# A change to a kernel

A Trainium2 kernel in raw Bass. Each change is traced through the code before it is run; then its result is given, and at the end why.

## The inputs

From the reference program:

~~~python
D_MODEL = 1024
BATCH = 1
SEQ = 256
DEPTH = 2
POOL_GROUPS = 4
POOL_GROUP_DIM = 128
POOL_WIDTH = POOL_GROUPS * POOL_GROUP_DIM
POOL_WINDOWS = (2, 4, 8, 16)
LRU_HEADS = 10
LRU_HEAD_DIM = 128
LRU_WIDTH = LRU_HEADS * LRU_HEAD_DIM
CONV_WIDTH = 4
LRU_C = 8.0
D_FF = 2816
EPS = 1e-6
IN_WIDTH = POOL_WIDTH + 2 * LRU_WIDTH + 2 * D_MODEL
GRID_W = 64
CTX_LEN = 256
N_MIXERS = 2
RMS_EPS = 1e-6
RW_HEAD = 64
RW_WIDTH = D_MODEL
RW_HEADS = RW_WIDTH // RW_HEAD
W_LORA = 64
A_LORA = 64
RW_IN_COLS = 4 * RW_WIDTH + 2 * (W_LORA + A_LORA)
RW_MIX_COLS = 3 * RW_WIDTH + 2 * (W_LORA + A_LORA)
GN_EPS = 64e-5
DA_HEADS = 8
DA_HEAD = 64
DA_VHEAD = 2 * DA_HEAD
DA_QW = DA_HEADS * 2 * DA_HEAD
DA_VW = DA_HEADS * DA_VHEAD
DA_GW = DA_VW
DA_IN_COLS = 2 * DA_QW + DA_VW + DA_GW
SUBLN_EPS = 1e-5
ROPE_THETA = 10000.0
ROPE_FREQS = DA_HEAD // 4
Q_BLOCK = 128
N_A = (DEPTH + 1) // 2
N_B = DEPTH // 2
_drawn_inputs = setup_inputs
def setup_inputs(seed=0):
    out = dict(first_inputs(seed))
    for name, value in second_inputs(seed + 1).items():
        if name != "x":
            out[name + "_2"] = value
    return out
def setup_inputs(seed=0):
    import zlib
    import numpy as np
    out = dict(_drawn_inputs(seed))
    spreads = {}
    factors = {'norm_ffn1': 4.375,
     'norm_mix': 3.768,
     'pool_b': 6.376,
     'conv_b': 3.109,
     'lru_b_a': 8.0,
     'lru_b_x': 8.0,
     'norm_ffn2': 5.512,
     'final_norm': 2.673,
     'norm_g_2': 6.323,
     'rw_w2_2': 64.0,
     'rw_a0_2': 6.805,
     'rw_a2_2': 7.511,
     'rw_ka_2': 2.861,
     'rw_gn_g_2': 64.0,
     'rw_gn_b_2': 64.0,
     'da_qn_2': 64.0,
     'da_kn_2': 64.0,
     'da_lam_2': 5.321,
     'da_subln_2': 64.0,
     'rw_kk_2': 8.0}
    for name, (base, spread) in spreads.items():
        noise = np.random.default_rng([zlib.crc32(name.encode()), seed]).standard_normal(out[name].shape)
        drawn = base * np.exp(spread * noise) if base else spread * noise
        out[name] = jnp.asarray(drawn.astype(out[name].dtype))
    for name, factor in factors.items():
        out[name] = (out[name] * factor).astype(out[name].dtype)
    return out
~~~

## The kernel

This version passes the check below. Parts that the changes do not touch are left out, as marked.

~~~python
import math
import numpy as np
import concourse.bass as bass
from concourse import mybir
F32 = mybir.dt.float32
ALU = mybir.AluOpType
ACT = mybir.ActivationFunctionType
AX_X = mybir.AxisListType.X
P = 128
D = 1024
DC = D // P
T = 256
EPS = 1e-6
LAYERS = 2
# ... lines 15 to 22 left out
SLOT_TILES = 16
RING = 5
BANKS = 8
def slots_of(tiles):
    return -(-tiles // (SLOT_TILES * RING)) * RING
MIXER_TILES = (PG + 2 * LH + 2 * DC) * DC + 2 * LH + PG + PG * DC + LH * DC + DC * DC
MIXER_PAD = -MIXER_TILES % SLOT_TILES
FIRST_TILES = 2 * 3 * FC * DC + MIXER_TILES + MIXER_PAD
FIRST_SLOTS = -(-LAYERS * FIRST_TILES // SLOT_TILES)
# ... lines 32 to 40 left out
PAIRS = D // (2 * HEAD)
# ... lines 42 to 53 left out
DA_HEADS = 8
GRID_W = 64
ROPE_FREQS = HEAD // 4
# ... lines 57 to 67 left out
LOADS_BEFORE_A = FIRST_SLOTS
SECOND_A_FROM = FIRST_SLOTS % RING
# ... lines 70 to 72 left out
RING_AT_REST = RING + LOADS_BEFORE_B
def part_left(ring_slot):
    return RING + LOADS_BEFORE_A + ring_slot - SECOND_A_FROM + 1
FIRST_PAIR_PARTS_LEFT = part_left(SECOND_A_FROM + SECOND_A_SLOTS - 3)
LAST_PART_LEFT = part_left(SECOND_A_FROM + SECOND_A_SLOTS - 5)
def landed_before(ring_part):
    return len(range(ring_part, LOADS_BEFORE_B, RING)) - (ring_part < RING_SHIFT)
def constants():
# ... lines 81 to 101 left out
    place = np.where((f // (2 * ROPE_FREQS) == 0)[:, None], (t // GRID_W)[None], (t % GRID_W)[None])
    angle = (place.astype(np.float32) * freq.astype(np.float32)[:, None]).astype(np.float32)
# ... lines 104 to 109 left out
    table.update(rope_turn=np.kron(np.eye(2), turn), rope_cos=np.tile(np.cos(angle), (2, 1)),
                 rope_sin=np.tile(np.sin(angle), (2, 1)))
# ... lines 112 to 123 left out
def down_plan():
    plan = []
    for i in range(DOWN_SLOTS):
        units = {}
        for place in range(QUADS):
            unit, pair = divmod(i * QUADS + place, DOWN_PAIRS)
            units.setdefault(unit, []).append((place, pair))
# ... lines 131 to 134 left out
class Order:
    def __init__(self, after=None, follow=None, **lanes):
# ... lines 137 to 140 left out
        self.place, self.taken_by = {}, {}
# ... lines 142 to 145 left out
    def add(self, name, by, lane="main"):
        self.lane_place[name] = lane, len(self.in_lane[lane])
        self.in_lane[lane].append(name)
        self.count[by] += 1
        self.taken_by[name] = by, self.count[by]
        self.place[name] = len(self.names)
        self.names.append(name)
    def take_earlier(self, name, passed):
        by, n = self.taken_by[name]
        self.taken_by[name] = by, n - len(passed)
        for one in passed:
            by, n = self.taken_by[one]
            self.taken_by[one] = by, n + 1
    def bank(self, name):
        lane, place = self.lane_place[name]
        return self.banks[lane][place % len(self.banks[lane])]
    def full(self, name):
        return self.full0 + self.place[name] + 1
    def taken(self, name):
        by, n = self.taken_by[name]
        return self.taken0[by] + n
    def one_round_before(self, name):
        lane, place = self.lane_place[name]
        names, banks = self.in_lane[lane], len(self.banks[lane])
        if place < banks:
# ... lines 171 to 174 left out
        else:
            name = names[place - banks]
# ... lines 177 to 241 left out
RKV_UNITS = 3 * DC // 2
# ... lines 243 to 245 left out
def second_a_order():
    o = Order(FIRST, follow={"late": "main", "side": "main"}, main=(0, 1, 2, 5, 6, 7), late=(), side=())
# ... lines 248 to 250 left out
    for u in range(RKV_UNITS):
# ... lines 252 to 258 left out
    for lane, banks in (("late", (0, 1, 2, 5)), ("side", (6, 7))):
        o.banks[lane] = sorted(banks, key=lambda bank: len(left) - 1 - left[::-1].index(bank))
    for m in range(3 * DC, 4 * DC):
        if m < 3 * DC + 2:
            kind = "wa"[m - 3 * DC]
            o.add((kind, 0, 0), "act", "side")
            o.add((kind, 0, 1), "act", "side")
        o.add(("rw_in", m), "act", "late")
        if m == 3 * DC + 1:
            o.add(("kk_norm", 0), "dve", "side")
# ... lines 269 to 273 left out
def scan_tiles(q, place):
    pair, g = divmod(q, GROUPS)
    inside, ahead, behind = 0 <= pair < PAIRS, pair + 1 < PAIRS, pair >= 1
# ... lines 277 to 285 stand in the diff
            names += [("bonus", pair, "dve")]
        if g == 3 and behind:
            names += [("o_norm", pair - 1, "dve")]
    if place == "end":
        if g == 0 and ahead:
            names += [("a", pair + 1, 0, "act"), ("a", pair + 1, 1, "act")]
        if g == 1 and behind:
            names += [("o_mean", pair - 1, "dve")]
        if g == 2 and behind:
            names += [("o_var", pair - 1, "act")]
        if g == 3 and pair + 2 < PAIRS:
            names += [("w", pair + 2, 0, "act"), ("w", pair + 2, 1, "act")]
# ... lines 298 to 303 stand in the diff
                o.add(tuple(name), by)
    return o
SCAN = scan_order()
ITEMS = tuple(("k", h) for h in range(DA_HEADS)) + tuple(("q", h) for h in range(DA_HEADS))
HALVES = 2 * DA_HEADS
def second_b_order():
# ... lines 310 to 314 left out
    for i, item in enumerate(ITEMS):
        o.add(item, "act")
        if i >= 1:
            o.add(("mean_square", i - 1), "act")
        if i >= 2:
# ... lines 320 to 325 stand in the diff
    o.add(("lam",), "act")
    o.add(("v_turned", 0), "act")
    for i in range(HALVES):
        o.add(("scores", i, 0), "act")
        o.add(("scores", i, 1), "act")
        if i >= 1:
            o.add(("probs_turned", i - 1), "act")
# ... lines 333 to 347 stand in the diff
    for i in range(1, HALVES):
        behind = [("probs_turned", i - 1)] + ([("v_turned", i // 2)] if i % 2 == 0 else [])
# ... lines 350 to 352 left out
SECOND_B = second_b_order()
class Semaphores:
    def __init__(self, nc):
        new = nc.alloc_semaphore
        self.first_half_landed = new("first_half_landed")
        self.slot_landed = [new(f"slot_landed_{r}") for r in range(RING)]
        self.bank_full = new("bank_full")
        self.slot_used = new("slot_used")
# ... lines 361 to 365 left out
        self.act_taken = new("act_taken")
        self.dve_chain = new("dve_chain")
# ... lines 368 to 410 left out
        self.lora_zeroed = new("lora_zeroed")
        self.lora_in = new("lora_in")
# ... lines 413 to 421 left out
        self.first_backward_ready = new("first_backward_ready")
# ... lines 423 to 438 left out
        self.g_ready = new("g_ready")
# ... lines 440 to 485 left out
class PeStream:
    def __init__(self, nc, pe, ring, psum, s):
        self.nc, self.pe, self.ring, self.psum, self.s = nc, pe, ring, psum, s
# ... lines 489 to 494 left out
    def wait_for_slot(self, slot):
        self.pe.wait_ge(self.s.slot_landed[slot % RING], (self.landed(slot % RING) + slot // RING + 1) * 16)
# ... lines 497 to 504 left out
    def product(self, name, moving, n=T, ready=None, out=None, last=True, amid=None):
        out = self.bank(name, n) if out is None else out
        for kc, rhs in enumerate(moving):
# ... lines 508 to 514 left out
            mm = self.nc.tensor.matmul(out, self.ring[:, slot % RING, i * P:(i + 1) * P], rhs,
# ... lines 516 to 518 left out
            elif self.to_release:
                mm.then_inc(self.s.slot_used, self.to_release)
# ... lines 521 to 525 left out
    def piece(self, out, rhs, start, stop):
# ... lines 527 to 529 left out
        mm = self.nc.tensor.matmul(out, self.ring[:, slot % RING, i * P:(i + 1) * P], rhs, start=start, stop=stop)
# ... lines 531 to 537 left out
    def finish(self, slots):
# ... lines 539 to 542 left out
        if left:
            self.pe.drain().then_inc(self.s.slot_used, left)
        self.to_release = 0
def build(nc, weights, ada_in, x_in, p1_in, lam_in, const_in, ctx_in, p2_in, c_in, lora_in, lam_vec_in, out):
    s = Semaphores(nc)
    psum = nc.alloc_psum_tensor("psum", [P, BANKS, 512], F32)
    ring = nc.alloc_sbuf_tensor("ring", [P, RING, SLOT_TILES * P], F32)
# ... lines 550 to 604 left out
    lora_of = second.take(2, 2, T2)
# ... lines 606 to 669 left out
    q_all, g_all = (rkv[:, (4 + i) * 4:(5 + i) * 4, :].rearrange("p a b -> p (a b)").rearrange("p (h t) -> p h t", t=T)
# ... lines 671 to 673 left out
    attn = Arena(arena, x_at).take(DA_HEADS, T)
    on_scan = Arena(arena, scan_at)
    squares, norms = on_scan.take(2, T2), on_scan.take(2, T2)
    v_feat = lora_of[:, 0, :, :]
    turned_sin = on_scan.take(T)
    maxima, sums = on_scan.take(2, 2), on_scan.take(2, 2)
    o_sums = on_scan.take(DA_HEADS, 2)
# ... lines 681 to 698 left out
    def direction(n, d, eng, tt, ts, link, t_):
# ... lines 700 to 702 left out
        eng.wait_ge(s.slot_used, RING_AT_REST if n else FIRST_PAIR_PARTS_LEFT)
# ... lines 704 to 715 left out
        done = s.first_backward_ready if eng_is_vector(n, d) else s.pair_ready
# ... lines 717 to 724 left out
    with nc.Block() as block:
        @block.sync
        def _(sp):
            for dst, src in ((x, x_in), (p1, p1_in)):
                sp.dma_start(dst, src).then_inc(s.loaded, 16)
            for i in range(LOADS_BEFORE_B):
                r = i % RING
                sp.wait_ge(s.slot_used, i + 1)
# ... lines 733 to 738 left out
            def load_b(i):
                r = (RING_SHIFT + i) % RING
                if i == 0:
                    sp.wait_ge(s.slot_used, RING_AT_REST)
# ... lines 743 to 753 left out
                else:
                    sp.wait_ge(s.slot_used, RING + LOADS_BEFORE_B + i - RING + 1)
# ... lines 756 to 781 left out
            for m in range(DC):
                sp.wait_ge(s.dve_taken, SECOND_B.taken(("da_out", m)))
# ... lines 784 to 786 left out
        def _(pe):
            st = PeStream(nc, pe, ring, psum, s)
            pe.sem_inc(s.slot_used, RING)
# ... lines 790 to 803 left out
            for lay in range(LAYERS):
                xgs = [xg[:, kc, :] for kc in range(DC)]
                def up(ffn, f, i):
# ... lines 807 to 809 left out
                    w = ring[:, slot % RING, :].rearrange("p (w q c) -> p w q c", w=4, q=QUADS)
# ... lines 811 to 813 left out
                    def block(bank, n, left, kind, right):
                        last = bank.shape[1] // P - 1
                        for pair in range(DC // 2):
                            mm = nc.tensor.matmul(bank[:, n * P:(n + 1) * P], left[:, kind, pair, :], right[:, pair, :],
                                                  start=(n == 0 and pair == 0), stop=(n == last and pair == DC // 2 - 1))
                            if st.to_release:
                                mm.then_inc(s.slot_used, st.to_release)
# ... lines 821 to 849 left out
                def down(ffn, f):
                    out_ = {}
                    for i, units in enumerate(DOWN_PLAN):
# ... lines 853 to 858 left out
                        w = ring[:, slot % RING, :].rearrange("p (w q c) -> p w q c", w=4, q=QUADS)
# ... lines 860 to 863 left out
                        for unit, pairs in units:
                            for bank, products in (("first", first), ("second", second)):
# ... lines 866 to 868 left out
                                for n, (left, kind, right) in enumerate(products):
                                    for place, pair in pairs:
                                        if unit == 0 and n == 0 and bank == "first":
                                            pe.wait_ge(s.forms_ready, f * DOWN_PAIRS + pair + 1)
                                        mm = nc.tensor.matmul(out_[name][:, n * P:(n + 1) * P], left[:, kind, place, :],
                                                              right[:, pair, :], start=(n == 0 and pair == 0),
                                                              stop=(n == len(products) - 1 and pair == DOWN_PAIRS - 1))
                                        if st.to_release:
                                            mm.then_inc(s.slot_used, st.to_release)
# ... lines 878 to 921 left out
            st.finish(FIRST_SLOTS)
            st.halved_slot = None
            st.start(SECOND_A)
            st.weights_from(lambda part: LOADS_BEFORE_A // RING, SECOND_A_FROM)
# ... lines 926 to 937 left out
            for c in range(2):
                st.k = at
                for i in range(2):
                    for kc in range(DC):
# ... lines 942 to 946 left out
                        mm = nc.tensor.matmul(lora_banks[i][:, c * T:(c + 1) * T], ring[:, slot % RING, tile_ * P:(tile_ + 1) * P],
# ... lines 948 to 959 left out
            def rkv_unit(u):
# ... lines 961 to 963 left out
                w = ring[:, slot % RING, :].rearrange("p (w q c) -> p w q c", w=4, q=QUADS)
                sum_ = sums_a[u % 2]
                t1, t2, t4, t3 = h_forms
                def block(out_, n, left, kind, right, closes):
                    for pair in range(DC // 2):
                        mm = nc.tensor.matmul(out_[:, n * T:(n + 1) * T], left[:, kind, pair, :], right[:, pair, :],
                                              start=(n == 0 and pair == 0), stop=(closes and pair == DC // 2 - 1))
                        if st.to_release:
                            mm.then_inc(s.slot_used, st.to_release)
# ... lines 973 to 993 left out
            for u in range(RKV_UNITS):
# ... lines 995 to 1012 left out
            def first_gram(q):
                pair, g = divmod(q, GROUPS)
                b = pair % 2
                if g == 0:
                    pe.wait_ge(s.pair_ready, pairs_ready(pair, 1))
                    if pair == 0 and q == 0:
                        pe.wait_ge(s.first_backward_ready, 1)
# ... lines 1020 to 1040 left out
            def lower_product(q, level):
                b = q % 2
                if level == 1:
                    pe.wait_ge(s.inverse_begun[b], q // 2 + 1)
                else:
                    pe.wait_ge(s.xy_taken[b], level_count(q, level - 1))
                for u in range(4):
                    for h in range(2):
                        mm = mm_(ps_t[b][halves[h], u, :], lt_all[halves[h], b, u, :], xy[halves[h], b, 0, u, :],
                                 start=True, stop=True)
                mm.then_inc(s.t_full[b], 1)
# ... lines 1052 to 1067 left out
            def low_rank(out_, kind, n, d):
                i, rows = 0 if kind == "w" else 1, halves[d]
                return mm_(out_, lora_w[rows, i, n, :], lora_of[rows, i, d, :], start=True, stop=True)
            def side(q, place):
                for name in scan_tiles(q, place):
                    kind, n = name[0], name[1]
                    name = name[:-1]
                    out_ = st.bank(name, T2)
                    if kind == "kv":
                        pe.wait_ge(s.gram_taken, q + 1)
                        pe.wait_ge(s.v_landed[q % 2], 4 * 16 * (q // 2 + 1))
                        for u in range(4):
                            jj, d = divmod(u, 2)
                            for h in range(2):
                                mm = mm_(out_[halves[h], u * HEAD:(u + 1) * HEAD], gram_at(q % 2, jj, d, h)[HEAD:P, 0:CHUNK],
                                         uv[HEAD:P, q % 2, u, h * HEAD:(h + 1) * HEAD], start=True, stop=True)
                    elif kind == "kk_norm":
                        mm = spread(out_, kk_root[:, n, :, :])
                    elif kind in ("w", "a"):
                        mm = low_rank(out_, *name)
                    elif kind == "o_mean":
                        pe.wait_ge(s.o_summed, n + 1)
                        mm = mm_(out_, mean_of_head, rkv[:, DC + n, :], start=True, stop=True)
                    elif kind == "o_var":
                        pe.wait_ge(s.o_squared, n + 1)
                        token_sums(out_, kk_sq)
                        continue
                    elif kind == "o_norm":
                        pe.wait_ge(s.o_inverse, n + 1)
                        mm = spread(out_, o_root)
                    elif kind == "bonus":
                        pe.wait_ge(s.bonus_in, n + 1)
                        mm = mm_(out_, same_head, tmp2, start=True, stop=True)
                    mm.then_inc(s.bank_full, 1)
# ... lines 1102 to 1143 left out
            pe.wait_ge(s.lora_in, 4)
# ... lines 1145 to 1153 left out
            first_gram(0)
            rw_in(4 * DC - 2)
# ... lines 1156 to 1172 stand in the diff
                    first_gram(q + 1)
                if k >= 0:
                    state_product(k)
                lower_product(q, 3)
# ... lines 1177 to 1182 left out
                side(q, "middle")
                lower_product(q, 4)
                if ahead:
                    lower_product(q + 1, 1)
# ... lines 1187 to 1189 left out
                if ahead:
                    next_inverse(q + 1, 1)
                lower_product(q, 5)
                if k >= 0:
                    solve(k + 1)
                side(q, "kv")
                if ahead:
                    lower_product(q + 1, 2)
# ... lines 1198 to 1200 left out
                side(q, "end")
                if ahead:
                    next_inverse(q + 1, 2)
            sb = PeStream(nc, pe, ring, psum, s)
            sb.start(SECOND_B)
            sb.weights_from(landed_before, RING_SHIFT)
            def rw_out(pieces):
                for kc, m in pieces:
                    pe.wait_ge(s.y_ready, kc + 1)
                    mm = sb.piece(psum[:, SECOND_B.bank(("rw_out", m)), :], gate[:, kc, :], kc == 0, False)
                    if sb.to_release:
                        mm.then_inc(s.slot_used, sb.to_release)
                        sb.to_release = 0
            def some(n, pieces):
                part, pieces[:n] = pieces[:n], []
                rw_out(part)
# ... lines 1217 to 1222 stand in the diff
                solve(k)
                some(4, pieces)
                out_and_state(k)
                some(4, pieces)
            some(4, pieces)
            pe.wait_ge(s.s_updated, 2 * TURNS + 1)
            pieces = [(kc, m) for kc in range(DC - 1) for m in (4, 5)]
            side(TURNS + 1, "end")
            some(4, pieces)
            side(TURNS + 2, "end")
            some(4, pieces)
            side(TURNS + 3, "middle")
            some(6, pieces)
            pe.wait_ge(s.dve_taken, SCAN.taken(("o_norm", PAIRS - 1)))
            pe.wait_ge(s.act_taken, SCAN.taken(("o_var", PAIRS - 1)))
            some(14, [(kc, m) for kc in range(DC - 1) for m in (6, 7)])
            pe.wait_ge(s.y_ready, DC)
            mean_squares = [psum[:, SECOND_B.bank(("da_mean_square", c)), 0:T] for c in range(2)]
# ... lines 1241 to 1248 left out
            for m in range(DC):
                mm = sb.piece(psum[:, SECOND_B.bank(("rw_out", m)), :], gate[:, DC - 1, :], False, True)
# ... lines 1251 to 1268 left out
            for c in range(2):
                sb.k = at
                for h in range(2):
                    for kc in range(DC):
# ... lines 1273 to 1277 left out
                        mm = mm_(first_banks[h][:, c * T:(c + 1) * T], ring[:, slot % RING, i * P:(i + 1) * P],
# ... lines 1279 to 1291 left out
            def half_of_v(h, half):
                out_ = v_bank[h % 2] if half else sb.bank(("v", h), T2)
                v_bank[h % 2] = out_
                for kc in range(half * 4, half * 4 + 4):
# ... lines 1296 to 1298 left out
                    elif sb.to_release:
                        mm.then_inc(s.slot_used, sb.to_release)
                        sb.to_release = 0
            def turned_v_of(h):
                pe.wait_ge(s.act_taken, SECOND_B.taken(("v", h)))
# ... lines 1304 to 1307 left out
            def gate_of(h):
                sb.product(("g", h), [h2[:, kc, T:] for kc in range(DC)])
# ... lines 1310 to 1314 left out
            def turned_probs(i):
                pe.wait_ge(s.probs_ready, i + 1)
                out_ = sb.bank(("probs_turned", i), T2)
# ... lines 1318 to 1320 left out
            def attend(h):
                pe.wait_ge(s.act_taken, SECOND_B.taken(("probs_turned", 2 * h + 1)))
# ... lines 1323 to 1326 left out
            def sums_of_o(h):
                pe.wait_ge(s.o_squared2, h + 1)
                out_ = sb.bank(("o_sums", h), 2)
# ... lines 1330 to 1332 left out
            def scale_of_o(h):
                pe.wait_ge(s.o_scales, 1)
                out_ = sb.bank(("o_scale", h))
                for c in range(2):
                    mm = mm_(out_[:, c * P:(c + 1) * P], o_sums[:, h, c:c + 1].to_broadcast([P, P]), identity,
                             start=True, stop=True)
                mm.then_inc(s.bank_full, 1)
# ... lines 1340 to 1345 stand in the diff
            pe.wait_ge(s.lam_in, 1)
            mm_(sb.bank(("lam",), 2), mean_of_d[0:HEAD, :], lam_cols[0:HEAD, 0:2], start=True, stop=True)\
                .then_inc(s.bank_full, 1)
            turned_v_of(0)
            for i in range(HALVES):
                if i == 0:
                    pe.wait_ge(s.turned_in, DA_HEADS + 1)
                elif i % 2 == 0:
                    pe.wait_ge(s.turned_in, DA_HEADS + i // 2 + 1)
                scores(i)
                if i >= 1:
                    turned_probs(i - 1)
# ... lines 1358 to 1383 stand in the diff
                for m in range(4):
# ... lines 1385 to 1392 stand in the diff
            sb.finish(RING_SHIFT + SECOND_B_SLOTS)
        @block.scalar
        def _(act):
            act.wait_ge(s.loaded, 2 * 16)
            act.wait_ge(s.tables_ready, 1)
            for lay in range(LAYERS):
# ... lines 1399 to 1412 left out
                def feed_forward(ffn, no):
# ... lines 1414 to 1419 left out
                    def gate_of(j):
                        if j < PLAIN:
                            act.wait_ge(s.dve_taken, FIRST.taken((lay, ffn, "a", j)))
                        else:
                            act.wait_ge(s.gate_in, f * UP_UNITS + j - PLAIN + 1)
                        nc.scalar.activation(sa[:, j % 2, :], ta[:, j % 2, :], ACT.Silu).then_inc(s.gate_silu, 1)
                    for j in range(PLAIN - 1):
                        gate_of(j)
                    if f == 0:
# ... lines 1429 to 1431 left out
                        nc.scalar.activation(c_vecs, c_vecs, ACT.Silu).then_inc(s.c_silu, 1)
                    for i in range(UP_UNITS):
                        gate_of(i + PLAIN - 1)
# ... lines 1435 to 1443 left out
                    gate_of(FC - 1)
# ... lines 1445 to 1503 left out
            for u in range(RKV_UNITS):
# ... lines 1505 to 1520 left out
                if u == RKV_UNITS - 2:
                    act.wait_ge(s.act_taken, SECOND_A.taken(("kk_sums", PAIRS - 1)))
                    nc.scalar.activation(kk_root, kk_root, ACT.Sqrt, bias=eps[:, 1:2]).then_inc(s.kk_rooted, 1)
                if u == RKV_UNITS - 1:
                    act.wait_ge(s.mixed, 2)
                    act.wait_ge(s.lora_zeroed, 1)
                    for i in range(2):
                        for d, rows in enumerate((slice(0, HEAD), slice(HEAD, P))):
                            nc.scalar.activation(lora_of[rows, i, d, :], lora_lo[rows, i, :],
                                                 ACT.Copy if i else ACT.Tanh).then_inc(s.lora_in, 1)
            def take_gate(m):
                act.wait_ge(s.bank_full, SECOND_A.full(("rw_in", m)))
                nc.scalar.activation(gate[:, m - 3 * DC, :], psum[:, SECOND_A.bank(("rw_in", m)), :],
                                     ACT.Silu).then_inc(s.act_taken, 1)
            def scan_tile(*name):
                order = SECOND_A if name in SECOND_A.place else SCAN
# ... lines 1537 to 1546 left out
            def take_gates(kind, n):
                if kind == "w" and n >= 1:
                    act.wait_ge(s.bonus_in, n)
                i, dst, scale, bias = (0, w_of(n), DECAY / 2, eps[:, 4:5]) if kind == "w" else (1, a_of(n), 0.5, eps[:, 5:6])
                order = SCAN if n else SECOND_A
                for d in range(2):
                    src = scan_tile(kind, n, d).rearrange("p (s t) -> p s t", s=2)
                    if d == 1:
                        src = src[:, :, ::-1]
                    at = (2 * i + d) * DC + n
                    nc.scalar.activation(dst[:, d, :].rearrange("p (s t) -> p s t", s=2), src, ACT.Tanh,
                                         scale=0.5, bias=half_b[:, at:at + 1]).then_inc(s.act_taken, 1)
                act.wait_ge(s.act_taken, order.taken((kind, n, 1)))
                nc.scalar.activation(dst, dst, ACT.Identity, scale=scale, bias=bias).then_inc(s.wa_ready, 1)
            def side_head(q):
# ... lines 1562 to 1568 left out
                if g == 3 and pair >= 1:
                    src = scan_tile("o_var", pair - 1)[:, 0:8].rearrange("p (c h) -> p c h", h=2)
                    if pair >= 2:
                        act.wait_ge(s.dve_taken, SCAN.taken(("o_norm", pair - 2)))
                    nc.scalar.activation(o_root, src, ACT.Sqrt, bias=eps[:, 2:3],
# ... lines 1574 to 1581 stand in the diff
                names = scan_tiles(q, "end")
                for kind in ("w", "a"):
                    if names and names[0][0] == kind:
                        take_gates(kind, names[0][1])
# ... lines 1586 to 1614 left out
            take_gates("w", 0)
            take_gates("a", 0)
            act.wait_ge(s.slot_used, LAST_PART_LEFT)
# ... lines 1618 to 1620 left out
            take_gate(3 * DC + 1)
            for m in range(3 * DC + 2, 4 * DC - 1):
                take_gate(m)
# ... lines 1624 to 1629 stand in the diff
                if k >= 0:
                    take_u(k)
                take_inverse(q, 3)
# ... lines 1633 to 1636 left out
                if ahead:
# ... lines 1638 to 1644 left out
                if ahead:
# ... lines 1646 to 1654 left out
            def tile_b(*name, n=T2):
                act.wait_ge(s.bank_full, SECOND_B.full(name))
                return psum[:, SECOND_B.bank(name), 0:n]
            for m in range(DC):
                act.wait_ge(s.ctx_added, m + 1)
                nc.scalar.activation(sq2[:, m, 0:T], xx[:, m, 0:T], ACT.Square).then_inc(s.out_squared, 1)
                act.wait_ge(s.dve_taken, SECOND_B.taken(("rw_out", m)))
                nc.scalar.activation(sq2[:, m, T:], xx[:, m, T:], ACT.Square).then_inc(s.out_squared, 1)
            def root_of(c):
                nc.scalar.activation(norm_buf[:, c * T:(c + 1) * T], tile_b("da_mean_square", c, n=T), ACT.Sqrt,
# ... lines 1665 to 1672 left out
            def root_of_item(i):
                n = T2 if ITEMS[i][0] == "k" else T
                src = tile_b("mean_square", i, n=n)
# ... lines 1676 to 1678 left out
            for i, (kind, h) in enumerate(ITEMS):
                x_all, n = (k_all, T2) if kind == "k" else (q_all, T)
                src = tile_b(kind, h, n=n)
# ... lines 1682 to 1686 left out
            def take_v(h):
                nc.scalar.activation(v_feat[:, h % 2, :], tile_b("v", h), ACT.Copy).then_inc(s.act_taken, 1)
            def take_v_turned(h):
                nc.scalar.activation(v_tok[:, h, :, :], tile_b("v_turned", h).rearrange("p (c e) -> p c e", c=4),
                                     ACT.Copy).then_inc(s.act_taken, 1)
            def take_probs_turned(i):
                h, qb = divmod(i, 2)
                nc.scalar.activation(probs_t[:, h % 2, :, qb * P:(qb + 1) * P],
                                     tile_b("probs_turned", i).rearrange("p (c q) -> p c q", c=4),
                                     ACT.Copy).then_inc(s.act_taken, 1)
            def take_g(h):
                nc.scalar.activation(g_all[:, h, :], tile_b("g", h, n=T), ACT.Copy).then_inc(s.act_taken, 1)
            def square_o(h):
                act.wait_ge(s.dve_taken, SECOND_B.taken(("o", h)))
# ... lines 1701 to 1706 stand in the diff
            for i in range(HALVES):
                if i >= 4 and i % 2 == 0:
# ... lines 1709 to 1714 left out
                for c in range(2):
                    nc.scalar.activation(probs[:, i % 2, c, :], tile_b("scores", i, c), ACT.Exp,
                                         bias=maxima[:, i % 2, c:c + 1], scale=SCALE,
                                         accum_out=sums[:, i % 2, c:c + 1]).then_inc(s.act_taken, 1)
# ... lines 1719 to 1742 stand in the diff
            link = Chain(pool, s.pool_chain)
            pool.wait_ge(s.slot_landed[2], 16)
# ... lines 1745 to 1822 left out
            pool.dma_start(lora_w, lora_in).then_inc(s.lora_loaded, 16)
# ... lines 1824 to 1846 left out
            pool.wait_ge(s.first_backward_ready, 1)
            bonus_input(0)
            for q in range((PAIRS + 1) * GROUPS):
                pair, g = divmod(q, GROUPS)
                n, was = pair + 1, pair - 1
                ahead, behind = n < PAIRS, was >= 0
                if g == 1:
# ... lines 1854 to 1857 left out
                    if ahead:
# ... lines 1859 to 1861 left out
                if g == 2 and ahead:
# ... lines 1863 to 1870 left out
        def _(dve):
# ... lines 1872 to 1907 left out
            def sum_slot(slot, before, sums_):
                dve.wait_ge(s.slot_landed[slot % RING], (slot // RING + 1) * 16)
                if before is not None:
                    dve.wait_ge(s.slot_used, RING + before + 1)
                w = ring[:, slot % RING, :].rearrange("p (w c) -> p w c", w=4)
# ... lines 1913 to 2138 left out
            def sum_rkv(u):
                slot = FIRST_SLOTS + 1 + u
# ... lines 2141 to 2170 left out
                dve.wait_ge(s.act_taken, SECOND_A.taken(("rw_in", 4 * DC + i)))
                mix(i, i, lora_lo[:, i, :], 3 * DC + i)
            for u in range(RKV_UNITS):
# ... lines 2174 to 2179 stand in the diff
                dve.wait_ge(s.bank_full, SECOND_A.full(("rkv", u, "p7")))
                tt(y_of_rkv, v_, p7[:, 0:T], ALU.add).then_inc(s.dve_taken, 1)
# ... lines 2182 to 2189 stand in the diff
                    nc.vector.reciprocal(kk_root, kk_root).then_inc(s.kk_inverse, 1)
                dve.wait_ge(s.bank_full, SECOND_A.full(("rkv", u, "p23")))
# ... lines 2192 to 2205 left out
            dve.wait_ge(s.slot_used, LAST_PART_LEFT)
# ... lines 2207 to 2261 left out
            def turn_squares(q):
                pair, g = divmod(q, GROUPS)
                if g == 0:
                    dve.wait_ge(s.pair_ready, pairs_ready(pair, 1))
                if q >= 1:
                    dve.wait_ge(s.squares_spilled[(q - 1) % 2], 4 * 16 * ((q - 1) // 2 + 1))
                stream, at = g // 2, g % 2 * 2 * CHUNK
                for d in range(2):
                    nc.vector.transpose(
                        squares_turned[:, 0:4, d::2, :].rearrange("p c u j -> p u c j"),
                        bk[:, pair % 2, d, 2 * g:2 * g + 2, :].rearrange("p u (c j) -> p u c j", j=SQUARE))
                    values = rkv[:, 2 * DC + pair, stream * T:(stream + 1) * T]
                    values = (values if d == 0 else values[:, ::-1])[:, at:at + 2 * CHUNK]
                    ins = nc.vector.transpose(
                        squares_turned[:, 4:6, d::2, :].rearrange("p c u j -> p u c j"),
                        values.rearrange("p (u c j) -> p u c j", u=2, c=2))
                ins.then_inc(s.squares_turned, 1)
# ... lines 2279 to 2296 left out
            def update_state(k):
# ... lines 2298 to 2302 left out
                    nc.vector.memset(s_state, 0.0).then_inc(s.s_updated, 1)
                    return
# ... lines 2305 to 2316 stand in the diff
                if k >= 0:
                    take_z(k)
                mask_lower(q, 3)
                invert_deviation(q)
                if ahead and q >= 1:
# ... lines 2322 to 2327 left out
                if ahead:
# ... lines 2329 to 2335 left out
                if ahead:
                    mask_lower(q + 1, 2)
                    turn_squares(q + 1)
# ... lines 2339 to 2347 left out
            def tile_b(*name, n=T2):
                return full2(SECOND_B, name, n)
            def take_b(ins, *name, wait=True):
                take2(SECOND_B, ins, name, wait)
            link(ts(subln, p2_col("subln", 0), 1.0 - LAM_INIT, None, ALU.mult))
            tt(lam_cols[0:HEAD, 0:2], lam_vec[0:HEAD, 0::2], lam_vec[0:HEAD, 1::2], ALU.mult).then_inc(s.lam_in, 1)
            def add_gated(m, c):
                part = slice(c * T, (c + 1) * T)
                return stt(xx[:, m, part], psum[:, SECOND_B.bank(("rw_out", m)), part], mod[:, 0, 2 * DC + m, c:c + 1],
                           xx[:, m, part], ALU.mult, ALU.add)
            for m in range(DC):
                dve.wait_ge(s.bank_full, SECOND_B.full(("rw_out", m)))
                add_gated(m, 0).then_inc(s.ctx_added, 1)
                take_b(add_gated(m, 1), "rw_out", m, wait=False)
            dve.wait_ge(s.dve_taken, SECOND_B.taken(("rw_out", DC - 1)))
            for c in range(2):
                part = slice(c * T, (c + 1) * T)
                dve.wait_ge(s.act_taken, SECOND_B.taken(("da_mean_square", c)))
# ... lines 2366 to 2371 left out
            for i in range(len(ITEMS) + 1):
                if i < len(ITEMS):
                    kind, h = ITEMS[i]
                    x_all, n = (k_all, T2) if kind == "k" else (q_all, T)
                    dve.wait_ge(s.act_taken, SECOND_B.taken(("mean_square", i)))
# ... lines 2377 to 2380 left out
                if i >= 1:
                    kind, h = ITEMS[i - 1]
                    x_ = k_all[:, h, T:T2] if kind == "k" else q_all[:, h, :]
                    src = tile_b("turned", i - 1, n=T)
# ... lines 2385 to 2388 left out
            dve.wait_ge(s.act_taken, SECOND_B.taken(("lam",)))
            link(tt(lam_cols[:, 4:5], lam_cols[:, 3:4], lam_cols[:, 2:3], ALU.subtract))
            link(ts(lam_cols[:, 5:6], lam_cols[:, 4:5], LAM_INIT, None, ALU.subtract))
            def take_output(h):
                take_b(nc.vector.tensor_copy(attn[:, h, :], tile_b("o", h, n=T)), "o", h, wait=False)
            for i in range(HALVES):
                b = i % 2
                for c in range(2):
                    link(nc.vector.tensor_reduce(maxima[:, b, c:c + 1], tile_b("scores", i, c), AX_X, ALU.max))
# ... lines 2398 to 2400 left out
                dve.wait_ge(s.act_taken, SECOND_B.taken(("scores", i, 1)))
# ... lines 2402 to 2406 left out
            take_output(DA_HEADS - 1)
            dve.wait_ge(s.o_rooted, 1)
# ... lines 2409 to 2415 stand in the diff
                take_b(stt(xx[:, m, T:], src, mod[:, 1, 2 * DC + m, 1:2], xx[:, m, T:], ALU.mult, ALU.add),
                       "da_out", m, wait=False)
# ... lines 2418 to 2426 left out
def kernel(**inputs):
# ... lines 2428 to 2460 left out
    parts.append(np.zeros((FIRST_SLOTS * SLOT_TILES - LAYERS * FIRST_TILES, P, P), np.float32))
# ... lines 2462 to 2465 left out
    parts += [second]
    da_in = tiles(a["da_in_2"][0])
# ... lines 2468 to 2474 stand in the diff
    stream = np.ascontiguousarray(stream.reshape(-1, SLOT_TILES, P, P).transpose(0, 2, 1, 3)).reshape(
        -1, P, SLOT_TILES * P)
# ... lines 2477 to 2503 left out
~~~

## The check

Each version is built for the chip and then run in the instruction-level simulator with its race detector on. The run must end, and the outputs must be finite and agree with the reference within bounds. A version can fail by a data race, a semaphore race, a deadlock, NaN or inf, wrong values, a read of memory that it has not written, or a refusal by the build. The simulator fills memory that was never written with NaN and refuses most reads of bytes that still belong to an earlier tile.

## Change 1, to the kernel above

~~~diff
--- before.py
+++ after.py
@@ -277,9 +277,9 @@
     if place == "kv":
         return [(place, q, "act")] if inside else []
     names = []
+    if place == "ahead":
+        names += [("w", 1, 0, "act"), ("w", 1, 1, "act")]
     if place == "middle":
-        if q == 0:
-            names += [("w", 1, 0, "act"), ("w", 1, 1, "act")]
         if g == 0 and ahead:
             names += [("kk_norm", pair + 1, "dve")]
         if g == 1 and inside:
@@ -298,6 +298,8 @@
     return names
 def scan_order():
     o = Order(SECOND_A, main=(6, 7))
+    for *name, by in scan_tiles(0, "ahead"):
+        o.add(tuple(name), by)
     for q in range((PAIRS + 1) * GROUPS):
         for place in PLACES:
             for *name, by in scan_tiles(q, place):
@@ -320,6 +322,7 @@
             o.add(("turned", i - 2), "dve")
     last = len(ITEMS) - 1
     o.add(("mean_square", last), "act")
+    o.add(("g", 0), "act")
     o.add(("turned", last - 1), "dve")
     o.add(("v", 0), "act", "values")
     o.add(("turned", last), "dve")
@@ -333,15 +336,15 @@
         if i >= 2 and i % 2 == 0:
             o.add(("v_turned", i // 2), "act")
         if i >= HALVES - 2:
-            o.add(("g", i - HALVES + 2), "act")
+            o.add(("g", i - HALVES + 3), "act")
         elif i % 2 == 1:
             o.add(("v", i // 2 + 1), "act", "values")
         if i >= 2 and i % 2 == 0:
             o.add(("o", i // 2 - 1), "dve")
         if i >= 3 and i % 2 == 1:
             o.add(("o_sums", (i - 3) // 2), "act")
-    for name in (("g", 2), ("probs_turned", HALVES - 1), ("g", 3), ("o", DA_HEADS - 1), ("g", 4), ("o_sums", DA_HEADS - 1),
-                 ("g", 5), ("g", 6), ("o_scale", 0), ("o_scale", 1), ("g", 7), *(("o_scale", h) for h in range(2, DA_HEADS))):
+    for name in (("g", 3), ("probs_turned", HALVES - 1), ("g", 4), ("o", DA_HEADS - 1), ("g", 5), ("o_sums", DA_HEADS - 1),
+                 ("g", 6), *(("o_scale", h) for h in range(4)), ("g", 7), *(("o_scale", h) for h in range(4, DA_HEADS))):
         o.add(name, "dve" if name[0] in ("o", "o_scale") else "act")
     for m in range(DC):
         o.add(("da_out", m), "dve", "values" if m == 3 else "main")
@@ -1156,17 +1159,19 @@
             lower_product(0, 1)
             last_gate = st.bank(("rw_in", 4 * DC - 1), T2)
             for kc in range(DC):
-                if kc == DC // 2:
+                if kc == 2:
                     next_inverse(0, 1)
+                if kc == 6:
+                    lower_product(0, 2)
                 mm = st.piece(last_gate, h2[:, kc, :], kc == 0, kc == DC - 1)
             mm.then_inc(s.bank_full, 1)
-            lower_product(0, 2)
             assert st.k == SECOND_A_FROM * SLOT_TILES + SECOND_A_TILES
             st.finish(SECOND_A_FROM + SECOND_A_SLOTS)
             st.start(SCAN)
             first_gram(1)
             next_inverse(0, 2)
             st.all_banks_empty(SCAN)
+            side(0, "ahead")
             for q in range(TURNS):
                 ahead, k = q + 1 < TURNS, 2 * (q - 1)
                 if ahead and q >= 1:
@@ -1217,6 +1222,7 @@
             pe.wait_ge(s.xy_taken[1], level_count(TURNS - 1, LEVELS - 1))
             pe.wait_ge(s.gram_taken, TURNS)
             pieces = [(kc, m) for kc in range(DC - 1) for m in range(4)]
+            some(2, pieces)
             for k in (2 * TURNS - 2, 2 * TURNS - 1):
                 state_product(k)
                 some(4, pieces)
@@ -1340,6 +1346,7 @@
             v_bank, last = [None, None], len(ITEMS) - 1
             half_of_v(0, 0)
             mean_square_of(last)
+            gate_of(0)
             turned(last - 1)
             half_of_v(0, 1)
             turned(last)
@@ -1358,26 +1365,25 @@
                 if i >= 2 and i % 2 == 0:
                     turned_v_of(i // 2)
                 if i >= HALVES - 2:
-                    gate_of(i - HALVES + 2)
+                    gate_of(i - HALVES + 3)
                 else:
                     half_of_v(i // 2 + 1, i % 2)
                 if i >= 2 and i % 2 == 0:
                     attend(i // 2 - 1)
                 if i >= 3 and i % 2 == 1:
                     sums_of_o((i - 3) // 2)
-            gate_of(2)
+            gate_of(3)
             turned_probs(HALVES - 1)
-            gate_of(3)
+            gate_of(4)
             attend(DA_HEADS - 1)
-            gate_of(4)
+            gate_of(5)
             sums_of_o(DA_HEADS - 1)
-            gate_of(5)
             gate_of(6)
-            scale_of_o(0)
-            scale_of_o(1)
+            for h in range(4):
+                scale_of_o(h)
             gate_of(7)
-            scale_of_o(2)
-            scale_of_o(3)
+            for h in range(4, DA_HEADS):
+                scale_of_o(h)
             outs = [sb.bank(("da_out", m)) for m in range(4)]
             for kc in range(DC):
                 pe.wait_ge(s.attn_ready, kc + 1)
@@ -1385,8 +1391,6 @@
                     mm = sb.piece(outs[m], attn[:, kc, :], kc == 0, kc == DC - 1)
                     if kc == DC - 1:
                         mm.then_inc(s.bank_full, 1)
-                if 4 + kc < DA_HEADS:
-                    scale_of_o(4 + kc)
             for m in range(4, DC):
                 sb.product(("da_out", m), [attn[:, h, :] for h in range(DA_HEADS)])
             assert sb.k == RING_SHIFT * SLOT_TILES + SECOND_B_TILES
@@ -1574,8 +1578,6 @@
                                          scale=1.0 / HEAD).then_inc(s.act_taken, 1)
             def side_middle(q):
                 pair, g = divmod(q, GROUPS)
-                if q == 0:
-                    take_gates("w", 1)
                 if g == 1 and pair + 1 < PAIRS:
                     exponentials(pair + 1, 1)
             def side_tail(q):
@@ -1624,6 +1626,7 @@
             take_inverse(0, 1)
             take_gate(4 * DC - 1)
             take_inverse(0, 2)
+            take_gates("w", 1)
             for q in range(TURNS):
                 ahead, k = q + 1 < TURNS, 2 * (q - 1)
                 side_head(q)
@@ -1701,6 +1704,7 @@
                 nc.scalar.activation(squares[:, h % 2, 0:T], attn[:, h, :], ACT.Square).then_inc(s.o_squared2, 1)
             def take_o_sums(h):
                 nc.scalar.activation(o_sums[:, h, :], tile_b("o_sums", h, n=2), ACT.Copy).then_inc(s.act_taken, 1)
+            take_g(0)
             take_v(0)
             nc.scalar.activation(lam_cols[:, 2:4], tile_b("lam", n=2), ACT.Exp, scale=float(D)).then_inc(s.act_taken, 1)
             take_v_turned(0)
@@ -1719,24 +1723,22 @@
                 if i >= 3 and i % 2 == 1:
                     square_o((i - 3) // 2)
                 if i >= HALVES - 2:
-                    take_g(i - HALVES + 2)
+                    take_g(i - HALVES + 3)
                 elif i % 2 == 1:
                     take_v(i // 2 + 1)
             take_o_sums(DA_HEADS - 2)
-            take_g(2)
+            take_g(3)
             take_probs_turned(HALVES - 1)
-            take_g(3)
+            take_g(4)
             square_o(DA_HEADS - 1)
-            take_g(4)
+            take_g(5)
             take_o_sums(DA_HEADS - 1)
             act.wait_ge(s.act_taken, SECOND_B.taken(("o_sums", DA_HEADS - 1)))
             nc.scalar.activation(o_sums, o_sums, ACT.Sqrt, bias=eps[:, 3:4], scale=float(D // P)).then_inc(s.o_rooted, 1)
-            take_g(5)
-            take_g(6)
-            nc.scalar.activation(g_all[:, 0:4, :], g_all[:, 0:4, :], ACT.Silu).then_inc(s.g_ready, 1)
-            take_g(7)
-            act.wait_ge(s.act_taken, SECOND_B.taken(("g", 7)))
-            nc.scalar.activation(g_all[:, 4:8, :], g_all[:, 4:8, :], ACT.Silu).then_inc(s.g_ready, 1)
+            act.wait_ge(s.act_taken, SECOND_B.taken(("g", 5)))
+            nc.scalar.activation(g_all[:, 0:6, :], g_all[:, 0:6, :], ACT.Silu).then_inc(s.g_ready, 1)
+            for h in (6, 7):
+                nc.scalar.activation(g_all[:, h, :], tile_b("g", h, n=T), ACT.Silu).then_inc(s.act_taken, 1)
         @block.gpsimd
         def _(pool):
             tt, ts = nc.gpsimd.tensor_tensor, nc.gpsimd.tensor_scalar
@@ -2174,6 +2176,9 @@
                 p16, p7, p23, p45 = (psum[:, SECOND_A.bank(("rkv", u, bank)), :] for bank in UNIT_BANKS)
                 p1_, v_ = p1_and_v[:, 0:T], p1_and_v[:, T:]
                 first_, second_ = shift_pad[:, 0, :, 1:T + 1], shift_pad[:, 1, :, 1:T + 1]
+                if u == RKV_UNITS - 1:
+                    dve.wait_ge(s.slot_used, RING + FIRST_SLOTS + u + 1)
+                    nc.vector.memset(lora_of, 0.0).then_inc(s.lora_zeroed, 1)
                 dve.wait_ge(s.rkv_p1, u + 1)
                 tt(v_, p1_, p16[:, T:], ALU.add).then_inc(s.dve_taken, 1)
                 dve.wait_ge(s.dve_taken, SECOND_A.taken(("rkv", u, "p16")))
@@ -2182,8 +2187,6 @@
                 if u + 1 < RKV_UNITS:
                     sum_rkv(u + 1)
                 else:
-                    dve.wait_ge(s.slot_used, RING + FIRST_SLOTS + u + 1)
-                    nc.vector.memset(lora_of, 0.0).then_inc(s.lora_zeroed, 1)
                     link(nc.vector.memset(restart, 1.0))
                     link(nc.vector.memset(restart[:, ::CHUNK], 0.0))
                     dve.wait_ge(s.kk_rooted, 1)
@@ -2305,12 +2308,12 @@
                 link(tt(s_state, psum[:, 0, 384:512].rearrange("p (u t) -> p u t", u=2), s_state, ALU.add))
                 tt(s_state, s_state, p_end[:, pair % 2, :, step:step + 1].to_broadcast([P, 2, HEAD]),
                    ALU.mult).then_inc(s.s_updated, 1)
+            dve.wait_ge(s.lora_in, 4)
+            turn_squares(0)
             begin_inverse(0)
             mask_lower(0, 1)
             mask_lower(0, 2)
             begin_inverse(1)
-            dve.wait_ge(s.lora_in, 4)
-            turn_squares(0)
             for q in range(TURNS):
                 ahead, k = q + 1 < TURNS, 2 * (q - 1)
                 side_head(q)
@@ -2409,7 +2412,10 @@
             nc.vector.reciprocal(o_sums, o_sums).then_inc(s.o_scales, 1)
             for h in range(DA_HEADS):
                 take_b(stt(attn[:, h, :], attn[:, h, :], subln, tile_b("o_scale", h, n=T), ALU.mult, ALU.mult), "o_scale", h)
-                dve.wait_ge(s.g_ready, h // 4 + 1)
+                if h < 6:
+                    dve.wait_ge(s.g_ready, 1)
+                else:
+                    dve.wait_ge(s.act_taken, SECOND_B.taken(("g", h)))
                 tt(attn[:, h, :], attn[:, h, :], g_all[:, h, :], ALU.mult).then_inc(s.attn_ready, 1)
             for m in range(DC):
                 src = tile_b("da_out", m, n=T)
@@ -2468,7 +2474,8 @@
     rw_out, da_out = tiles(a["rw_out_2"][0]), tiles(a["da_out_2"][0])
     third = np.concatenate([t_.reshape(-1, P, P) for t_ in (
         *(rw_out[m0:m1, :DC - 1].transpose(1, 0, 2, 3) for m0, m1 in ((0, 4), (4, 6), (6, 8))), rw_out[:, DC - 1],
-        da_in[DC:2 * DC], da_in[:DC], da_in[2 * DC:], da_out[:4].transpose(1, 0, 2, 3), da_out[4:])])
+        da_in[DC:2 * DC], da_in[:DC], da_in[2 * DC, :4], da_in[3 * DC], da_in[2 * DC, 4:], da_in[2 * DC + 1:3 * DC],
+        da_in[3 * DC + 1:], da_out[:4].transpose(1, 0, 2, 3), da_out[4:])])
     assert len(third) == SECOND_B_TILES
     parts += [third]
     stream = np.concatenate(parts)
~~~

### Trace

1. The hunks, in order.
   - `scan_tiles`: ("w", 1, 0) and ("w", 1, 1) move from "middle" of q = 0 to a new place "ahead". Banks 6 and 7.
   - `scan_order`: "ahead" is added before the turns.
   - `second_b_order`: ("g", 0) comes after the last `mean_square`; later g's shift by one; the `o_scale` tiles come in two groups of four.
   - PE, end of the mixer input: `next_inverse(0, 1)` at kc 2, `lower_product(0, 2)` at kc 6, then `side(0, "ahead")`.
   - PE, scan tail: `some(2, pieces)` before the last state products.
   - PE, attention: `gate_of(0)` early, gates shifted, scales before `da_out`.
   - ACT: `take_gates("w", 1)` before the turns; gate takes shifted; one Silu over six heads and two Silus straight from PSUM; `g_ready` counts once.
   - DVE: memset of `lora_of` earlier in the last unit; `turn_squares(0)` before `begin_inverse(0)`; new waits before the gate multiply.
   - Host: the tile order of `da_in`.

2. SCAN order. Does the bank rotation move? Before, the q = 0 "middle" list began w1_0, w1_1, then ("kk_norm", 1). Now "ahead" gives w1_0 and w1_1, and "middle" begins with `kk_norm`. If "middle" is the first non-empty place of q = 0 in `PLACES` (its definition is left out), the sequence is identical. If "kv" came first there, the order would change, but `Order` would still be built from the new list. PE issues ahead, middle, kv, end, which fits the former. `scan_tiles(0, "ahead")` meets no other branch, so there are two names and no duplicate. PE runs `st.all_banks_empty(SCAN)` first, so banks 6 and 7 are empty when the two products write.

3. Operands and takes of w1. `low_rank` reads `lora_of`, and PE already has `pe.wait_ge(s.lora_in, 4)`. ACT takes w1 after `take_gate(4 * DC - 1)` and `take_inverse(0, 2)`, both of which PE feeds before `side(0, "ahead")`. Could ACT hang on `act.wait_ge(s.bonus_in, n)` with n = 1? Pool runs `pool.wait_ge(s.first_backward_ready, 1)` then `bonus_input(0)`. PE's `first_gram(0)` already needs that same event and pair 0. No printed line makes the first bonus wait for the q = 0 turn; the body of `bonus_input` is left out. The `w_of(1)` bytes are written only after w1 is full, hence after `st.finish` released the ring. The old call in `side_middle` is removed, so nothing is taken twice.

4. `lower_product(0, 2)` inside the last gate's group. Could `start=True` clear the written-bits of the open group? The Trainium skill (PSUM) says a clear covers the bank and the quadrants written, so sharing a bank would spoil the sum. `lower_product(0, 1)` fills `ps_t[0]` before the gate begins, and its DVE reader runs beside the gate in both versions. `ps_t[0]` is therefore not the gate's bank, and level 2 uses the same `ps_t[0]`. Overwriting level 1 waits on `pe.wait_ge(s.xy_taken[b], level_count(q, level - 1))`.

5. Does that wait hang inside the open gate? It needs `mask_lower(0, 1)` on DVE and, if counted, `take_inverse(0, 1)` on ACT. ACT's `take_inverse(0, 1)` stands before `take_gate(4 * DC - 1)`, and its product is issued at kc 2. DVE reaches `mask_lower(0, 1)` after `lora_in` 4, `turn_squares(0)` and `begin_inverse(0)`. `turn_squares(0)` waits on `pairs_ready(0, 1)`, which `first_gram(0)` has also waited for, and skips the spill wait at q = 0. None of these needs the gate to end. No cycle.

6. `turn_squares(0)` earlier. Formerly `mask_lower(0, 2)` put it behind the last gate's matmuls. Could `squares_turned` or the landing buffers lie over `h2` or a ring slot still being read? The layout is left out. The kept wait `dve.wait_ge(s.lora_in, 4)` names its own dependency, and DVE has already passed `LAST_PART_LEFT`. The inputs `bk` and `rkv` are ready by `pair_ready`. No printed line shows an overlap; this remains the main unseen point.

7. Earlier memset of `lora_of`. At u = 11 the wait is `RING + FIRST_SLOTS + 12`. Unit u uses slot `FIRST_SLOTS + 1 + u`, so the value means that unit 10's slot was released. The increment rides on a matmul of unit 11: `if st.to_release: mm.then_inc(s.slot_used, st.to_release)`. Does unit 11 need DVE work that stands after the memset? `sum_rkv(11)` was made during unit 10, and the next DVE wait, `s.rkv_p1` at 12, itself needs unit 11's first products. The release comes without later DVE work. Since PE matmuls complete in order, unit 10's reads are finished at that value. ACT's write still waits on `lora_zeroed`. Whether other unit-11 data lies there is not printed; the value that guards the bytes is unchanged.

8. `some(2, pieces)`. The list has 7 × 4 = 28 pieces. The loop takes 3 × 4 twice, 24, and the next `some(4, pieces)` takes the rest: 2 + 24 + 2 = 28. Pieces (0, 0) and (0, 1) need `y_ready` 1, from pair 0, long ready. Their weights are tiles 0 and 1 of the first second-half slot, whose load waits on `RING_AT_REST`. The banks are guarded by the waits on `xy_taken[1]` and `gram_taken`, both before the new call. These were waited before the state products too, so they read as guards of the `rw_out` banks; the bank list is left out.

9. Host stream against PE. The `rw_out`, k and q weights are 64 + 64 + 64 = 192 tiles, 12 whole slots. Then come `da_in[2 * DC, :4]` at tiles 0 to 3 (`half_of_v(0, 0)`), `da_in[3 * DC]` at 4 to 11 (`gate_of(0)`), and `da_in[2 * DC, 4:]` at 12 to 15 (`half_of_v(0, 1)`). One slot exactly. Heads 1 to 7 of v follow for i = 0 to 13, then gates 1 and 2 at i = 14 and 15, then 3 to 7. Tile counts are unchanged, and a slot begins only on a first tile of a half or gate.

10. SECOND_B order against PE and ACT. Order: mean_square(last), g0, turned(last − 1), v0, turned(last), lam. PE issues the same. ACT takes g0, v0, lam, v_turned 0, in the order's act counts. At i = 15 the order is probs_turned 14, g2, o_sums 6; ACT's `take_g(2)` precedes `take_o_sums(6)`. The tail g3, probs_turned 15, g4, o7, g5, o_sums 7, g6, scales 0 to 3, g7, scales 4 to 7 matches PE. `g_all[:, 0, :]` is written earlier; it is a part of `rkv` separate from `q_all`, and v of the scan is finished by `y_ready` DC.

11. Tail waits. Could PE wait for an `o_scale` bank that DVE cannot free? DVE takes scale 0 and then needs `g_ready` 1. ACT reaches that Silu after g5 and o_sums 7, both issued by PE before `gate_of(6)`. For h = 6 and 7, DVE waits on `SECOND_B.taken(("g", h))`; ACT increments `act_taken` on those very Silus, after g5 and o_sums 7, as counted. PE's g7 needs only earlier takes. All scales now precede `outs`, so `da_out` banks wait on takes that need no later PE work.

12. Values and legality. ACT waits for g5 before the in-place Silu over heads 0 to 5, which covers all six writes. Heads 6 and 7 go from PSUM to SBUF in fp32, legal for ACT. The printed `g_ready` waits ask for 1 only, so the lost second increment starves nobody. `scale_of_o` waits on `o_scales`, after the reciprocal.

13. Weighing. Orders, counts, tile stream and waits agree. The riskiest new access is `turn_squares(0)` beside the last gate, closed only by `lora_in` and `pair_ready` as far as the lines show; next come the early `rw_out` pieces, closed by `gram_taken` and `xy_taken[1]`. If either failed it would be a data race. The forecast is a pass.

Verdict before the run: it passes the check (chance of passing: 73 in 100).

### Result

The version failed with a data race.

~~~text
RaceCondition: Single-core race (core 0)
READ(ring) without proper synchronization with prior op WRITE(ring) which is DVE instruction #2111, but this READ is only synchronized with DVE instructions through #2110.
Prior Instruction I-22976 : DVE TensorTensor wait:S[dve_chain]>=636 out=[dt.float32@ring_set+3136:[[10240, 128], [128, 8], [1, 64]]] in=[dt.float32@arena_set+41678:[[42900, 128], [1, 512]], dt.float32@arena_set+4166:[[42900, 128], [1, 512]]] op=AluOpType.mult  update:S[first_backward_ready]++1
Current Instruction I-22981 : DVE StreamTranspose out=[dt.float32@arena_set+40174:[[42900, 128], [64, 2], [128, 4], [1, 32]]] in=[dt.float32@ring_set+3072:[[10240, 128], [1, 256]]] 
~~~

## Trying a fix

The message pairs two DVE instructions. Prior #2111, a TensorTensor that waits `dve_chain` 636, writes `ring` and its completion raises `first_backward_ready`. The current StreamTranspose reads `ring` at 3072, width 256, over that write from 3136; it matches the `bk` transpose in `turn_squares(0)`. DVE is synchronised only through #2110. `turn_squares` waits for `pair_ready`, but `done = s.first_backward_ready if eng_is_vector(n, d) else s.pair_ready` makes the vector half of pair 0 report on the other semaphore. Step 6 overlooked this. Formerly `begin_inverse(0)` and two `mask_lower` calls stood in front, likely tying DVE to PE, whose `first_gram(0)` waits for both semaphores. The move ahead of `begin_inverse(0)` set it off. DVE needs its own completion wait; placed before the call, it keeps the move.

~~~diff
--- before.py
+++ after.py
@@ -2310,4 +2310,5 @@
                    ALU.mult).then_inc(s.s_updated, 1)
             dve.wait_ge(s.lora_in, 4)
+            dve.wait_ge(s.first_backward_ready, 1)
             turn_squares(0)
             begin_inverse(0)
~~~

The wait covers #2111, the one DVE write the message leaves open, since everything through #2110 was already synchronised. Its increment comes from an earlier DVE instruction that depends on nothing after the wait, so no deadlock arises, and no count changes. PE and Pool wait for the same value 1. What remains is a second fault hidden behind this one: the bytes of `squares_turned`, the early `rw_out` pieces or the shifted gates. A pass is likely. Chance of passing: 82 in 100.

The patched version passed the check.

The run confirms that a wait on `first_backward_ready` closes the reported race and that no second fault stops the check; the patched version was not run on a chip. The patch cures the fault with the order the read needs: `turn_squares(0)` stays ahead of `begin_inverse(0)`, and no part of the change is given up. The forecast's "the one DVE write the message leaves open" is too strong: the message names one, yet its synchronisation ends at #2110.

## Why change 1 failed

The rule comes from the message: a DVE read of bytes that an earlier DVE instruction wrote needs a wait covering that write or an explicit drain. Before the change, waits on PE results likely supplied it. That is inferred: the bodies of `begin_inverse` and `mask_lower` are left out, and only the wait of `first_gram(0)` on `first_backward_ready` is printed.

For a chip the matter is unclear. The Trainium skill's VectorE page says the DRAIN does not make such a read safe, but its stale cases are a `[P,1]` scalar and the writer's last ≈32 bf16 columns, in the next DVE op.

The trace in hindsight. Step 6 went wrong: "The inputs `bk` and `rkv` are ready by `pair_ready`." That assumed one semaphore covers both directions.

Step 3 had named `first_backward_ready` for Pool and PE, yet step 6 did not ask whether DVE still learned of it. Step 5 compared `turn_squares(0)` with `first_gram(0)` on `pairs_ready(0, 1)` and dropped the second wait, which is printed under `if pair == 0 and q == 0`. Comparing all the waits of the two would have shown the gap before the run.

Step 6 looked for an overlap of buffers instead, and step 13 therefore called `lora_in` and `pair_ready` the closing waits, which they are not for this read; its sentence that the waits agree fails with it. The trace did rank this access as the riskiest and named a data race as its failure.

To carry over. When a read on the Vector engine is moved ahead of instructions that waited on another engine's results, list every semaphore its producers signal, the Vector engine's own earlier writes included, and check that the read is still ordered after each, by a wait of its own, through another engine's result or, for the Vector engine's own earlier writes, by an explicit drain. A special first-trip semaphore is easily left out when a consumer waits only on the general one.
